# Normalisation, convolution, attention and feed-forward layers of a 512-token sequence model

A Trainium2 kernel in Tile, and a series of changes to it. Each change is traced through the code, then its result is given.

The activations live in eight tiles `x[k]` of 128 features by 512 tokens. Weights are loaded by `wdma_to` into three "wraw" buffers and split by `wsplit_to` into a high part (ScalarE) and a low part (VectorE), and `mm3` adds three matmuls per step into a PSUM bank. Generators such as `mt` and `mts` yield after each step; `run` then calls `tick`, which issues due entries of `delayed` and one entry of the queue `back`, so that other engines' work falls between the matmuls. A norm sums squares with `colsum`, takes `rsqrt` by Newton steps and broadcasts the result through `spread_a` and `spread_b`. Tiles of one tag share that tag's buffers, dependencies are tracked for every tile, and inside `manual_schedule` the printed order is the issue order.

## The inputs

The reference program's inputs, by name, type and shape:

~~~text
x: float32 [1, 512, 1024]
mem: float32 [1, 256, 1024]
g_mix: float32 [2, 1024]
w_in_a: float32 [1, 1024, 1792]
b_glu: float32 [1, 1536]
w_dw_a: float32 [1, 31, 768]
b_dw_a: float32 [1, 768]
ln_g: float32 [1, 768]
ln_b: float32 [1, 768]
g_kv: float32 [1024]
w_kvf: float32 [1024, 1548]
b_f: float32 [12]
w_in_b: float32 [1, 1024, 1024]
g_mem: float32 [1024]
w_mem_kv: float32 [2, 1024, 512]
w_out: float32 [2, 1024, 1024]
g_ffn: float32 [2, 1024]
w_up: float32 [2, 1024, 5632]
w_dw_f: float32 [2, 3, 5632]
b_dw_f: float32 [2, 5632]
w_down: float32 [2, 2816, 1024]
g_final: float32 [1024]
w_in_2: float32 [2, 1024, 2816]
w_out_2: float32 [2, 1024, 1024]
pre_g_2: float32 [2, 1024]
post_g_2: float32 [2, 1024]
ln_a_g_2: float32 [2, 512]
ln_a_b_2: float32 [2, 512]
spatial_w_2: float32 [2, 8, 128, 128]
spatial_b_2: float32 [2, 8, 128]
q_norm_g_2: float32 [2, 64]
k_norm_g_2: float32 [2, 64]
~~~

## The kernel

This version passes the check below. Parts that the changes do not touch are left out, as marked.

~~~python
from collections import deque
from contextlib import ExitStack
import concourse.bass as bass
import concourse.tile as tile
from concourse import mybir
from concourse._compat import with_exitstack
F32 = mybir.dt.float32
F32R = mybir.dt.float32r
I32 = mybir.dt.int32
AF = mybir.ActivationFunctionType
ALU = mybir.AluOpType
AX = mybir.AxisListType
ENG = mybir.EngineType
S = 512
D = 1024
KD = 8
MEM = 256
DFF = 2816
NP = DFF // 128
CH = 768
TAPS = 31
STEPS = 6
TAP0 = 4 * STEPS
NT = TAPS - TAP0
VW = S + 32
VAW = 256 + 12
RMS_EPS = 1e-6
LN_EPS = 1e-5
GROUPS = [list(range(0, 6)), list(range(6, 12)), list(range(12, 17)), list(range(17, 22))]
# ... lines 30 to 42 left out
    def add(*names, cols=1024):
        plan.extend((n, cols) for n in names)
# ... lines 45 to 79 left out
PLAN, OFFS, WTOTAL = weight_plan()
ORDER = [n for n, _ in PLAN]
PCOLS = [
    ("g_mix", 16), ("b_glu", 12), ("w_dw_a", 6 * NT), ("b_dw_a", 6), ("ln_g", 6), ("ln_b", 6),
    ("g_kv", 8), ("b_f", 1), ("fq", 3), ("fk", 3), ("g_mem", 8), ("g_ffn", 16), ("w_dw_f", 2 * 44 * 3), ("b_dw_f", 88),
    ("g_final", 8), ("pre_g", 16), ("post_g", 16), ("qn", 2), ("kn", 2), ("onehot", 12), ("sel", 2),
    ("lng2", 8), ("lnb2", 8),
]
# ... lines 88 to 91 left out
PTOTAL = _at
OPB = 34
YB = 16
FOXS = (3,)
WRAW = 3
WLO = 3
WHI = 4
THB = 4
GF = 2
WARM = 16
VB = 3
SUBS = 4
NHT = 3
NPRE = 0
TURN = 4
@with_exitstack
def two_blocks_kernel(ctx: ExitStack, tc: tile.TileContext, xT, memT, wflat, params, ident_d, mask_d,
                      rope, sbrow, pgrow, out):
    nc = tc.nc
    V, A, G, T = nc.vector, nc.scalar, nc.gpsimd, nc.tensor
    gp = ctx.enter_context(tc.tile_pool(name="gp", bufs=1))
    pp = ctx.enter_context(tc.tile_pool(name="pp", bufs=1, space=bass.MemoryType.PSUM))
    def op(dt=F32R, n="op"):
        return gp.tile([128, 512], dt, tag="op", name=n, bufs=OPB)
    def ps(tag, bufs):
        return pp.tile([128, 512], F32, tag=tag, name=tag, bufs=bufs)
    def ps_mm():
        return ps("mm", 4)
    def ps_s():
        return ps("s", 2)
    def ps_t():
        return ps("t", 2)
    def small(shape, n, bufs=4):
        return gp.tile(shape, F32, tag=n, name=n, bufs=bufs)
    prm = gp.tile([128, PTOTAL], F32, name="prm")
    gmix = gp.tile([128, 16], F32, name="gmix")
    ident = gp.tile([128, 128], F32, name="ident")
    identr = gp.tile([128, 128], F32R, name="identr")
    maskr = gp.tile([128, 128], F32R, name="maskr")
    mraw = op(F32, "mraw")[:, :128]
    ones = gp.tile([128, 128], F32, name="ones")
    onesr = gp.tile([128, 128], F32R, name="onesr")
    gfp = gp.tile([128, 8], F32, name="gfp")
    qg8 = gp.tile([128, 2], F32, name="qg8")
    x = [gp.tile([128, S], F32, name=f"x{k}") for k in range(KD)]
    def P(name, i=0, w=1):
        if name == "g_mix":
            return gmix[:, i:i + w]
        o = POFF[name][0] + i
        return prm[:, o:o + w]
    def tt(o, a, b, f):
        V.tensor_tensor(out=o, in0=a, in1=b, op=f)
    def stt(o, a, s, b, f0, f1):
        V.scalar_tensor_tensor(out=o, in0=a, scalar=s, in1=b, op0=f0, op1=f1)
    def ts(o, a, s1, f0, s2=None, f1=None):
        if f1 is None:
            V.tensor_scalar(out=o, in0=a, scalar1=s1, scalar2=None, op0=f0)
        else:
            V.tensor_scalar(out=o, in0=a, scalar1=s1, scalar2=s2, op0=f0, op1=f1)
    def act(o, a, f, **k):
        A.activation(out=o, in_=a, func=f, **k)
    def f32(ap):
        return ap.bitcast(F32)
    def mm(o, l, r, start, stop):
        T.matmul(out=o, lhsT=l, rhs=r, start=start, stop=stop)
    def mm3(o, lh, ll, rh, rl, start, stop):
        mm(o, lh, rh, start, False)
        mm(o, lh, rl, False, False)
        mm(o, ll, rh, False, stop)
    clock = [0]
    delayed = []
    back = deque()
    def later(n, fn):
        delayed.append((clock[0] + n, fn))
    def tick():
        clock[0] += 1
        while delayed and min(d[0] for d in delayed) <= clock[0]:
            i = min(range(len(delayed)), key=lambda j: delayed[j][0])
            delayed.pop(i)[1]()
        if back:
            back.popleft()()
    def flush():
        while delayed:
            i = min(range(len(delayed)), key=lambda j: delayed[j][0])
            delayed.pop(i)[1]()
    def drain():
        while back or delayed:
            tick()
    def run(gen, n=None):
        for _ in gen:
            tick()
            if n is not None:
                n -= 1
                if n == 0:
                    return False
        return True
    def chain(gens):
        for g in gens:
            yield from g
    def split(src, hi, lo, n=0):
        A.copy(hi, src)
        if n:
            later(n, lambda: tt(lo, src, f32(hi), ALU.subtract))
        else:
            tt(lo, src, f32(hi), ALU.subtract)
    def split_scaled(src, s, hi, lo, n=0):
        act(hi, src, AF.Copy, scale=s)
        if n:
# ... lines 200 to 204 left out
    def wdma_to(i):
        while wat["dma"] <= min(i, len(ORDER) - 1):
            n = wat["dma"]
            off, c = OFFS[ORDER[n]]
            raws[n] = gp.tile([128, 1024], F32, tag="wraw", name="wraw", bufs=WRAW)
            nc.sync.dma_start(out=raws[n][:, :c], in_=wflat[off:off + 128 * c].rearrange("(p c) -> p c", p=128))
            wat["dma"] += 1
    def wsplit_to(i):
        while wat["split"] <= min(i, len(ORDER) - 1):
            n = wat["split"]
            wdma_to(n)
            if ORDER[n][:2] in ("cd", "ws"):
                return
            c = OFFS[ORDER[n]][1]
            raw = raws.pop(n)
            hi = gp.tile([128, 1024], F32R, tag="whi", name="whi", bufs=WHI)
            lo = gp.tile([128, 1024], F32R, tag="wlo", name="wlo", bufs=WLO)
            split(raw[:, :c], hi[:, :c], lo[:, :c])
            parts[n] = hi, lo
            wat["split"] += 1
            wdma_to(n + 2)
    def raw_weights(name):
# ... lines 227 to 230 left out
        return raws.pop(i)
    def weights(name):
        i = ORDER.index(name)
        wsplit_to(i)
        return i, parts.pop(i)
    def mt(name, ops, evac, ks=None, ahead=2):
        i, (hi, lo) = weights(name)
        o = ps_mm()
        n = len(ops)
        w = ops[0][0].shape[-1]
        for e, k in enumerate(ks or range(n)):
            c = slice(k * 128, (k + 1) * 128)
            mm3(o[:, :w], hi[:, c], lo[:, c], ops[k][0], ops[k][1], e == 0, e == n - 1)
            if e == 1:
                wsplit_to(i + ahead)
            yield
        evac(o)
    def mts(names, ops, evacs):
        ws = []
        for n in names:
            i, w = weights(n)
            ws.append(w)
        os = [ps_mm() for _ in names]
        for k in range(KD):
            c = slice(k * 128, (k + 1) * 128)
            for (hi, lo), o in zip(ws, os):
                mm3(o, hi[:, c], lo[:, c], ops[k][0], ops[k][1], k == 0, k == KD - 1)
            yield
        wsplit_to(i + 2)
        for e, o in zip(evacs, os):
            e(o)
    def token_major(names, ops, width, per, evac, ahead=2):
        nb = ops[0][0].shape[-1] // 128
        os = [ps_mm() for _ in range(nb)]
# ... lines 265 to 276 left out
        for t in range(nb):
            evac(t, os[t])
    def token_blocks(names, ops, width, per, evac):
        ws = []
        for n in names:
# ... lines 282 to 295 left out
    def colsum(srcs, rhs, w=1):
        nb = srcs[0].shape[-1] // 128
        o = ps_t()
        ov = o[:, :nb * len(srcs) * w].rearrange("p (b s w) -> p b s w", b=nb, w=w)
        for s, src in enumerate(srcs):
            for b in range(nb):
                mm(ov[:, b, s, :], src[:, b * 128:(b + 1) * 128], rhs, True, True)
        return ov
    def rsqrt(o, v):
        n = v.shape[-1]
        i = gp.tile([128, 40], I32, tag="rsi", name="rsi", bufs=1)[:, :n]
        t = gp.tile([128, 40], F32, tag="rst", name="rst", bufs=1)[:, :n]
        ts(i, v.bitcast(I32), 1, ALU.logical_shift_right)
        ts(o.bitcast(I32), i, -1.0, ALU.mult, float(0x5F3759DF), ALU.add)
        for _ in range(3):
            tt(t, o, o, ALU.mult)
            stt(t, t, -0.5, v, ALU.mult, ALU.mult)
            stt(o, t, 1.5, o, ALU.add, ALU.mult)
    def spread_a(r, w=128):
        nb = r.shape[1]
        R = gp.tile([128, 4, 128], F32, tag="spread", name="spread", bufs=1)
        V.tensor_copy(R[:, :nb, :].rearrange("p b (g w) -> p b g w", w=w),
                      r.unsqueeze(3).to_broadcast([128, nb, 128 // w, w]))
        return R, nb
    def spread_b(Rn, dst):
        R, nb = Rn
        o = ps_t()
        for b in range(nb):
            T.transpose(out=o[:, b * 128:(b + 1) * 128], in_=R[:, b, :], identity=ident)
        A.copy(dst, o[:, :nb * 128])
    def rb_tile():
        return gp.tile([128, S], F32, tag="rb", name="rb", bufs=1)
    class Sq:
        def __init__(self, n=S, tag="ss"):
            self.ss = gp.tile([128, n], F32, tag=tag, name=tag, bufs=1)
            self.n = n
            self.first = True
        def add(self, src, n=0, **k):
# ... lines 334 to 337 left out
            q = gp.tile([128, S], F32, tag="sq", name="sq", bufs=2)[:, :self.n]
# ... lines 339 to 343 left out
    class Norm:
        def __init__(self, sq, d=D, eps=RMS_EPS):
            self.sq, self.d, self.eps = sq, d, eps
        def a(self):
            c = colsum([self.sq.ss], ones[:, 0:1])[:, :, 0, 0]
            n = c.shape[-1]
            v = small([128, 4], "var")
            self.r = small([128, 4], "rs4")
            ts(v[:, :n], c, 1.0 / self.d, ALU.mult, self.eps, ALU.add)
            rsqrt(self.r[:, :n], v[:, :n])
            self.R = spread_a(self.r[:, :n].unsqueeze(2))
        def b(self, dst=None):
            self.rb = rb_tile() if dst is None else dst
            spread_b(self.R, self.rb)
    def feed(k, gname, gi, sq=None, h=None, n=0):
        h = h or (op(), op())
        split_scaled(x[k], P(gname, gi + k), h[0], h[1], n)
        if sq is not None:
            sq.add(x[k], n)
        return h
    def residual(hs, sq, gname, gi):
        def done(m, o):
            tt(x[m], x[m], o, ALU.add)
            hs.append(feed(m, gname, gi, sq, None, 1))
        return done
    HALVES = ((slice(0, 64), slice(64, 128)), (slice(64, 128), slice(0, 64)))
    def stack_hi(src, tiles, dup):
        for hh, (r, o) in enumerate(HALVES):
            t = tiles[2 * hh] if dup else tiles[hh]
            A.copy(t[r], src[r])
            if dup:
                A.copy(t[o], src[r])
    def stack_lo(src, tiles, dup):
        for hh, (r, o) in enumerate(HALVES):
            if dup:
                h, l = tiles[2 * hh], tiles[2 * hh + 1]
                tt(l[r], src[r], f32(h[r]), ALU.subtract)
                A.copy(l[o], f32(l[r]))
            else:
                t = tiles[hh]
                tt(t[o], src[r], f32(t[r]), ALU.subtract)
    class Pair:
# ... lines 386 to 407 left out
        def exps(self, hh, i):
            nk = self.nks[i]
            p = self.wp.tile([128, nk], F32, tag=f"p{i}", name=f"p{i}", bufs=3)
            self.p[hh][i] = p
            c = 4 * hh + i
            act(p, self.s[:, :nk], AF.Exp, bias=self.nm, scale=self.scale(hh, i) if self.scale else 1.0,
                accum_out=self.sums[:, c:c + 1])
        def first(self, j):
            return next(i for i, nk in enumerate(self.nks) if nk > j * 128)
        def turn(self, hh, j):
            i0 = self.first(j)
            self.t[hh] = ps_t()
            for i in range(i0, 4):
                T.transpose(out=self.t[hh][:, (i - i0) * 128:(i - i0 + 1) * 128],
                            in_=self.p[hh][i][:, j * 128:(j + 1) * 128], identity=ident)
        def turn_out(self, hh, j):
            w = (4 - self.first(j)) * 128
            th = self.wp.tile([128, S], F32, tag="th", name="th", bufs=THB)[:, :w]
# ... lines 426 to 441 left out
        def sums_b(self):
            self.rb = self.wp.tile([128, S], F32, tag="arb", name="arb", bufs=1)
            spread_b(self.R, self.rb)
        def finish(self):
            on = self.wp.tile([128, S], F32, tag="on", name="on", bufs=1)
            tt(on, self.o, self.rb, ALU.mult)
            self.sink(on)
    def attention(pairs, fill):
        for n in range(len(pairs) + 1):
            a = pairs[n] if n < len(pairs) else None
            b = pairs[n - 1] if n else None
            if a:
                a.begin()
            for g in range(8):
                hh, i = divmod(g, 4)
                if not a and g > b.nj:
                    break
                turn = b and g < b.nj
                if a:
                    a.scores(hh, i)
                if turn:
                    b.turn(0, g)
                    b.turn(1, g)
                if b and 0 < g <= b.nj:
                    b.product(g - 1)
                if a:
                    a.maxima(hh, i)
                if turn:
                    b.turn_out(0, g)
                    b.turn_out(1, g)
                if a:
                    a.exps(hh, i)
                if b and g == 0:
                    b.sums_a()
                if b and g == 1:
                    b.sums_b()
                fill(n, g)
                if b and g == b.nj:
                    b.finish()
# ... lines 481 to 490 left out
            def prep(p=p, t=t):
                qd = [qd_tile() for _ in range(4)]
                stack_hi(qs[t], qd, True)
                stack_lo(qs[t], qd, True)
                p.terms = [[(qd[2 * hh + a], ks[t][:, hh * 256:(hh + 1) * 256]) for a in range(2)]
                           for hh in range(2)]
# ... lines 497 to 500 left out
    wp0 = ln0.enter_context(tc.tile_pool(name="l0", bufs=1, reuse_waits="tile"))
    dp = ln0.enter_context(tc.tile_pool(name="dram", bufs=1, space=bass.MemoryType.DRAM))
    part = ExitStack()
    wp = part.enter_context(tc.tile_pool(name="l0a", bufs=1, reuse_waits="tile"))
# ... lines 505 to 516 left out
    for c in range(4):
# ... lines 518 to 520 left out
        mem_raw.append(m)
    sq = Sq()
    norm = Norm(sq)
    m_sq = Sq(MEM, "ss2")
    m_norm = Norm(m_sq)
    mem_ops = []
    mrb = wp0.tile([128, MEM], F32, name="mrb")
    def mem_feed(c):
        hi, lo = op(), op()
        for a in range(2):
            cs = slice(a * MEM, (a + 1) * MEM)
            m_sq.add(mem_raw[c][:, cs])
            split_scaled(mem_raw[c][:, cs], P("g_mem", 2 * c + a), hi[:, cs], lo[:, cs])
            mem_ops.append((hi[:, cs], lo[:, cs]))
    vc = []
    vs = op(F32, "vs")
    parked = []
    taps = deque()
    raws4 = {}
    def load(i):
        raws4[i] = wp0.tile([128, 4, VW - 4], F32, tag="vr", name="vr", bufs=3)
        for r in range(4):
            nc.gpsimd.dma_start(out=raws4[i][32 * r:32 * r + 32, :, :],
                                in_=parked[i].rearrange("(g c) n -> c g n", g=4)[:, :, r:r + VW - 4])
    def conv(i):
        w = raw_weights(f"cd.{i}")
        o = ps_mm()
        for t in range(STEPS):
            for g in range(4):
                c = (t * 4 + g) * 32
                mm(o[32 * g:32 * g + 32, :], w[:, c:c + 32], raws4[i][:, g, 4 * t:4 * t + S],
                   t == 0, t == STEPS - 1)
            yield
        tt(vc[i], o, vc[i], ALU.add)
        if i == 0:
            back.extend([centre_c, centre_a, centre_b, lambda: centred(0)])
            back.extend([lambda j=j: centred(j) for j in range(1, 6)])
        elif i < 5:
            back.append(lambda: moments(i))
    def last_taps(i, v):
        def tap(n):
            if n == 0:
                vc.append(op(F32, "vc"))
            y = vc[i]
            src, w = v[:, TAP0 + n:TAP0 + n + S], P("w_dw_a", i * NT + n)
            if n == 0:
                act(y, src, AF.Identity, scale=w, bias=P("b_dw_a", i))
            else:
                stt(y, src, w, y, ALU.mult, ALU.add)
        taps.extend([lambda n=n: tap(n) for n in range(NT)])
    centre = {}
    vq = Sq()
    def centre_c():
        centre["c"] = colsum([vc[0]], ones[:, 0:1])[:, :, 0, 0]
    def centre_a():
        mu = small([128, 4], "mu")
        ts(mu, centre["c"], 1.0 / 128, ALU.mult)
        centre["R"] = spread_a(mu.unsqueeze(2))
    def centre_b():
        centre["b"] = op(F32, "mub")
        spread_b(centre["R"], centre["b"])
    def centred(i):
        tt(vc[i], vc[i], centre["b"], ALU.subtract)
        if i == 0:
            moments(0)
    def moments(i):
        vq.add(vc[i])
        if i:
            tt(vs, vs if i > 1 else vc[0], vc[i], ALU.add)
    def gated(i, oa, og):
        v = wp0.tile([128, VW], F32, tag="v", name="v", bufs=VB)
        V.memset(v[:, :30], 0.0)
        V.memset(v[:, S + 30:], 0.0)
        g = wp0.tile([128, S], F32, tag="gg", name="gg", bufs=1)
# ... lines 595 to 598 left out
        d = dp.tile([128, VW], F32, tag="vd", name="vd", bufs=6)
# ... lines 600 to 605 left out
    with tc.manual_schedule():
# ... lines 607 to 622 left out
        for m, k in order + [(1, KD - 1)]:
# ... lines 624 to 627 left out
            if m == 0:
                if k + 3 < KD:
                    h.append(feed(k + 3, "g_mix", 0))
                if k > 2:
                    for _ in range(2):
                        if done < KD:
                            sq.add(x[done])
                            done += 1
        V.memset(ones, 1.0)
        A.copy(identr, ident)
        A.copy(maskr, mraw)
        A.copy(onesr, ones)
        tt(gfp, P("g_final", 0, 8), P("pre_g", 0, 8), ALU.mult)
        ts(qg8, P("qn", 0, 2), 0.125, ALU.mult)
        wsplit_to(3)
    pause = [lambda: None] * 5
    back.extend(pause[:4])
    back.append(norm.a)
    back.extend(pause)
    back.append(norm.b)
    back.append(lambda: gated(0, *hold))
    back.extend([lambda c=c: mem_feed(c) for c in range(4)])
    back.extend(pause + pause[:3])
    back.append(m_norm.a)
    back.extend(pause + pause[:2])
    back.append(lambda: m_norm.b(mrb))
    def gate(i):
        pair = []
        yield from mt(f"ga.{i}", h, pair.append)
        yield from mt(f"gg.{i}", h, pair.append)
        gated(i, *pair)
    with tc.manual_schedule():
        run(gate(1))
        run(gate(2))
    memk = [[], []]
    memv = [op(F32, "memv") for _ in range(2)]
    def mem_key(l):
        def evac(o):
            kf = wp0.tile([128, MEM], F32, tag="mkf", name="mkf", bufs=2)
            tt(kf, o[:, :MEM], mrb, ALU.mult)
            kt = op()
            memk[l].append(kt)
            t = [kt[:, :MEM], kt[:, MEM:]]
            later(28 * l, lambda: stack_hi(kf, t, False))
            later(28 * l + 1, lambda: stack_lo(kf, t, False))
        return evac
    def mem_value(l, ahead=2):
        def evac(t, o):
            cs = slice(t * 256, (t + 1) * 256)
            act(memv[l][:, cs], o[:, :256], AF.Copy, scale=m_norm.r[:, t:t + 1])
        return token_major([f"mv{l}.{c}" for c in range(2)], mem_ops, 256, 4, evac, ahead)
    def queries(to, alloc, nm):
        def evac(o):
            q = alloc()
            stt(q, o, 0.125, nm.rb, ALU.mult, ALU.mult)
            to.append(q)
        return evac
    qs = []
    to_q = queries(qs, lambda: wp0.tile([128, S], F32, tag="qm", name="qm", bufs=2), norm)
# ... lines 687 to 693 left out
    pairs[0].prep()
    gates = chain([gate(i) for i in range(3, 6)])
    def fill(n, s):
        if n == 0 and s == 4:
            pairs[1].prep()
        if taps:
            taps.popleft()()
        run(gates, GF)
    attention(pairs, fill)
    for _ in gates:
        if taps:
            taps.popleft()()
        tick()
    back.extend(taps)
    with tc.manual_schedule():
        for i in range(6):
            if 1 <= i < 4:
                load(i + 2)
            if i == 5:
                drain()
                first = ORDER.index("mk1.0")
                back.extend([lambda: wsplit_to(first), lambda: wsplit_to(first + 1)])
                act(small([128, 1], "ov"), ones[:, :1], AF.Silu)
            run(conv(i))
        moments(5)
        keys = chain([mt(f"mk1.{t}", mem_ops, mem_key(1), None, 0) for t in range(2)])
        run(keys, 8)
        c = colsum([vs, vq.ss], ones[:, 0:1])[:, :, :, 0]
        dm, var, r = (small([128, 4], n) for n in ("mu", "var", "rs4"))
        ts(dm, c[:, :, 0], 1.0 / CH, ALU.mult)
        R = spread_a(dm.unsqueeze(2))
        ts(var, c[:, :, 1], 1.0 / CH, ALU.mult)
        m2 = small([128, 4], "m2", 1)
        tt(m2, dm, dm, ALU.mult)
        tt(var, var, m2, ALU.subtract)
        ts(var, var, 0.0, ALU.max, LN_EPS, ALU.add)
        rsqrt(r, var)
        dmb = op(F32, "dmb")
        spread_b(R, dmb)
        R = spread_a(r.unsqueeze(2))
        for i in range(SUBS):
            G.tensor_tensor(out=vc[i], in0=vc[i], in1=dmb, op=ALU.subtract)
        wsplit_to(first + 3)
        run(keys, 8)
        lnb = rb_tile()
        spread_b(R, lnb)
        mixed = list(memo)
        hs, sq = [], Sq()
        done = residual(hs, sq, "g_ffn", 0)
        gen = mts(["o0.0", "o0.1"], mixed, [lambda o, m=m: done(m, o) for m in range(2)])
        def normed(i):
            if i >= SUBS:
                tt(vc[i], vc[i], dmb, ALU.subtract)
            stt(vc[i], vc[i], P("ln_g", i), lnb, ALU.mult, ALU.mult)
            act(vc[i], vc[i], AF.Silu, bias=P("ln_b", i))
            hl = op(), op()
            A.copy(hl[0], vc[i])
            mixed.append(hl)
        def normed_lo(i):
            hl = mixed[2 + i]
            tt(hl[1], vc[i], f32(hl[0]), ALU.subtract)
        wsplit_to(first + 4)
        normed(0)
        run(keys)
        run(gen, 2)
        mem1 = mem_value(1, 0)
        for i, n in enumerate((3, 3, 2, 4, 3, 1)):
            if i < 5:
                normed(i + 1)
            normed_lo(i)
            run(mem1, n)
            if i == 2:
                wsplit_to(first + 5)
            run(gen, 1)
        run(mem1)
    run(gen)
    part.close()
    ln0.close()
    def ffn(l, h, sq, done):
        with tc.tile_pool(name=f"ffn{l}", bufs=1, reuse_waits="tile") as wp:
            norm = Norm(sq)
            ops = {}
            ys = {}
            def half(i, hf, o):
                wn = ("ug", "uv")[hf]
                w = POFF["w_dw_f"][0] + (l * 44 + hf * NP + i) * 3
                u = wp.tile([128, S], F32, tag=wn, name=wn, bufs=2)
                y = wp.tile([128, S], F32, tag="y" + wn, name="y" + wn, bufs=2)
                tt(u, o, norm.rb, ALU.mult)
                act(y, u, AF.Copy, scale=prm[:, w + 2:w + 3])
                ys[i, hf] = y
                def taps():
                    stt(y[:, 1:], u[:, :S - 1], prm[:, w + 1:w + 2], y[:, 1:], ALU.mult, ALU.add)
# ... lines 787 to 791 left out
                    ops[i] = [wp.tile([128, S], F32R, tag="yop", name="yop", bufs=YB) for _ in range(2)]
# ... lines 793 to 821 left out
    with tc.tile_pool(name="l1", bufs=1, reuse_waits="tile") as wp:
        norm = Norm(sq1)
        qs, hold = [], []
        to_q = queries(qs, lambda: wp.tile([128, S], F32, tag="qm", name="qm", bufs=2), norm)
# ... lines 826 to 833 left out
        Q = []
# ... lines 835 to 840 left out
        def qd_tile():
            return wp.tile([128, S], F32R, tag="qd", name="qd", bufs=6)
# ... lines 843 to 845 left out
        def fill(n, s):
            if n == 0 and s == 4:
                pairs[1].prep()
            run(qgen, 2)
# ... lines 850 to 852 left out
        y = wp.tile([128, S], F32, tag="th", name="fy", bufs=THB)
        e = wp.tile([128, S], F32, tag="th", name="fe", bufs=THB)
        u = wp.tile([128, S], F32, tag="th", name="fu", bufs=THB)
        cum = wp.tile([128, S], F32, tag="th", name="fc", bufs=THB)
        ch = wp.tile([128, S], F32R, tag="p3", name="ch", bufs=3)
        st = wp.tile([128, S], F32, name="st")
        kx = [wp.tile([128, S], F32R, name=f"kx{i}") for i in range(4)]
        fr = gp.tile([128, 4, 128], F32, tag="spread", name="spread", bufs=1)
        V.memset(fr, 0.0)
        def gates():
            o = ps_t()
            for b in range(4):
# ... lines 865 to 888 left out
            def evac(t, o):
                if t % 2 == 0:
                    val[c][t // 2] = op(F32, "val")
                cs = slice((t % 2) * 256, (t % 2) * 256 + 256)
                act(val[c][t // 2][:, cs], o[:, :256], AF.Copy, scale=norm.r[:, t:t + 1])
                if c == 0:
                    ts(fr[:, t, :].rearrange("p (g w) -> p g w", w=16)[:, :, :12],
                       o[:, 256:VAW].unsqueeze(1).to_broadcast([128, 8, 12]), norm.r[:, t:t + 1], ALU.mult)
# ... lines 897 to 903 left out
        K = []
        def key(o):
            kf = wp.tile([128, S], F32, tag="qm", name="kf", bufs=2)
# ... lines 907 to 913 left out
        def fox(p):
# ... lines 915 to 921 left out
            def prep():
                ks = [wp.tile([128, S], F32R, tag="ks", name="ks", bufs=4) for _ in range(2)]
                kr = kx[2 * (p % 2):2 * (p % 2) + 2]
                stack_hi(K[p], ks, False)
                yield
                stack_lo(K[p], ks, False)
                for hh, (r, o) in enumerate(HALVES):
                    A.copy(kr[hh][r], f32(ks[hh][r]))
                yield
                yield
                yield
                qd = [qd_tile() for _ in range(4)]
                stack_hi(Q[p], qd, True)
                yield
                for hh, (r, o) in enumerate(HALVES):
                    l = qd[2 * hh + 1]
                    tt(l[r], Q[p][r], f32(qd[2 * hh][r]), ALU.subtract)
                    G.tensor_scalar(out=l[o], in0=st[o], scalar1=P("onehot", 2 * p + hh)[o], scalar2=1.0,
                                    op0=ALU.mult, op1=ALU.mult)
                yield
                pair.terms = [[(qd[2 * hh], ks[hh]), (qd[2 * hh + 1], kr[hh])] for hh in range(2)]
# ... lines 943 to 952 left out
        def fill(n, s):
            p = n + 1
            if s == 0 and p < 6:
                nexts[p] = pairs[p].prep()
            if run(kgen, 2 if s in FOXS and n < 5 else 1):
                if n >= 5 and len(outk) < 6:
                    outk.append(next(ogen))
                tick()
            if p in nexts:
                next(nexts[p], None)
# ... lines 963 to 976 left out
    class NormTwo:
        def a(self):
            c = colsum([sq1.ss, sq2.ss], ones[:, 0:1])[:, :, :, 0]
            v = small([128, 4], "var")
            rf = small([128, 4], "rs4")
            ts(v, c[:, :, 0], 1.0 / D, ALU.mult, RMS_EPS, ALU.add)
            rsqrt(rf, v)
            v = small([128, 4], "var")
            r = small([128, 4], "rs4")
            ts(v, c[:, :, 1], 1.0 / D, ALU.mult)
            tt(v, v, rf, ALU.mult)
            tt(v, v, rf, ALU.mult)
            ts(v, v, RMS_EPS, ALU.add)
            rsqrt(r, v)
            tt(r, r, rf, ALU.mult)
            self.r, self.rf = r, rf
            self.R = spread_a(r.unsqueeze(2))
        def b(self):
            self.rb = rb_tile()
            spread_b(self.R, self.rb)
            self.R = spread_a(self.rf.unsqueeze(2))
        def c(self):
            self.rbf = wp.tile([128, S], F32, name="rbf")
            spread_b(self.R, self.rbf)
    for l in range(2):
        with tc.tile_pool(name=f"b{l}", bufs=1, reuse_waits="tile") as wp:
            def work(tag, bufs=1, dt=F32):
                return wp.tile([128, S], dt, tag=tag, name=tag, bufs=bufs)
            cos, sin = work("cos"), work("sin")
            sbt = wp.tile([128, 4, 128], F32, name="sbt")
# ... lines 1007 to 1028 left out
            def squares(o):
                q = op(F32, "rsq")
                act(q, o, AF.Square)
                sqs.append(q)
            def key(o):
                raw = op(F32, "raw")
                act(raw, o, AF.Copy, scale=P("kn", l))
                squares(o)
                kraw.append(raw)
            def query(o):
                raw = op(F32, "raw")
                act(raw, o, AF.Copy, scale=qg8[:, l:l + 1])
                squares(o)
                back.extend(turned(raw, Qs, False))
            if l == 0:
                run(mt("bk0", h, key))
                flush()
                norm.a()
                for t in range(4):
                    run(mt(f"bq0.{t}", h, query))
                    if t == 0:
                        norm.b()
                    if t == 1:
                        norm.c()
            else:
                with tc.manual_schedule():
                    for m in range(8 - NHT, 8):
                        out_half(m, cuts[0])
                    turn = out_norm(cuts[0])
                    for m in range(8 - NHT, 8):
                        out_half(m, cuts[1])
                        if m == 8 - NHT:
                            turn()
                            update(0, cuts[0])
                    turn = out_norm(cuts[1])
                    ws = []
                    for n in ("bk1", "bq1.0", "bq1.1"):
                        ws.append(weights(n)[1])
                    os = [ps_mm() for _ in ws]
                    for cs in cuts:
                        for k in range(KD):
                            if k < KD - 1:
                                update(k + 1, cs)
                            update_lo(k, cs)
                            c = slice(k * 128, (k + 1) * 128)
                            for (hi, lo), o in zip(ws, os):
                                mm3(o[:, cs], hi[:, c], lo[:, c], h[k][0][:, cs], h[k][1][:, cs], k == 0, k == KD - 1)
                            if cs is cuts[0] and k == TURN:
                                turn()
                        if cs is cuts[0]:
                            update(0, cuts[1])
                wsplit_to(ORDER.index("bq1.1") + 2)
                for e, o in zip((key, query, query), os):
                    e(o)
                norm.a()
                run(mt(f"bq{l}.2", h, query))
                norm.b()
                run(mt(f"bq{l}.3", h, query))
            fac = small([128, 4, 10], "fac", 1)
            fr = small([128, 4, 10], "fr", 1)
            def head_norms():
                c = colsum(sqs, P("sel", 0, 2), 2)
                r2 = small([128, 4], "r2", 1)
                tt(r2, norm.r, norm.r, ALU.mult)
                ts(fac, c.rearrange("p b s w -> p b (s w)"), 1.0 / 64, ALU.mult)
                tt(fac, fac, r2.unsqueeze(2).to_broadcast([128, 4, 10]), ALU.mult)
                ts(fac, fac, RMS_EPS, ALU.add)
                rsqrt(fr.rearrange("p b s -> p (b s)"), fac.rearrange("p b s -> p (b s)"))
                tt(fac, fr, norm.r.unsqueeze(2).to_broadcast([128, 4, 10]), ALU.mult)
            def key_scale():
                R = spread_a(fac[:, :, 0:2], 64)
                f = work("sw", 2)
                def s1():
                    spread_b(R, f)
# ... lines 1103 to 1109 left out
            def gate_value(t, o):
                v = wp.tile([128, S], F32, tag=f"p{t}", name="va", bufs=3)
# ... lines 1112 to 1131 left out
            def attn_value(o):
                vt = work("vt")
                tt(vt, o, norm.rb, ALU.mult)
                def turn():
                    o = ps_t()
                    for b in range(4):
                        T.transpose(out=o[:, b * 128:(b + 1) * 128], in_=vt[:, b * 128:(b + 1) * 128], identity=ident)
                    vv.append(op(F32, "vv"))
                    A.copy(vv[0], o)
# ... lines 1141 to 1182 left out
                def evac(o):
                    u = work("u")
                    tt(u, o, norm.rb, ALU.mult)
                    tt(z[t], z[t], u, ALU.mult)
                return evac
            def gate_a(t):
                def evac(o):
                    g = work(f"g{t}") if t > 1 else work(("cos", "sin")[t])
                    tt(g, o, norm.rb, ALU.mult)
                    ga.append(g)
# ... lines 1193 to 1213 left out
            if l == 0:
                for k in range(KD):
                    back.append(lambda k=k: stt(x[k], x[k], P("g_final", k), norm.rbf, ALU.mult, ALU.mult))
            def fill(n, s):
                if run(jobs, 2):
                    tick()
                if n == 4 and s < 4:
                    if s == 0:
                        run(jobs)
                    finish_a(s)
            attention(pairs, fill)
            drain()
            kin = [4, 5, 6, 0, 1, 2, 3, 7]
            ops = ya + yb
            if l == 0:
                sq, sq1 = Sq(), Sq(tag="ss2")
                og, h = [], []
                def out_tile(m):
                    def evac(o):
                        g = op(F32, "og")
                        sq.add(o, 1)
                        act(g, o, AF.Copy, scale=P("post_g", m))
                        og.append(g)
                    return evac
                for m in range(8 - NHT):
                    run(mt(f"bo0.{m}", ops, out_tile(m), kin))
                flush()
                cuts = (slice(0, 256), slice(256, 512))
                ws = []
                for m in range(8 - NHT, 8):
                    i, w = weights(f"bo0.{m}")
                    ws.append(w)
                wsplit_to(i + NPRE)
                og.extend([op(F32, "og") for _ in range(NHT)])
                rb = rb_tile()
                def out_half(m, cs):
                    o = ps_mm()[:, :256]
                    hi, lo = ws[m - 8 + NHT]
                    for e, k in enumerate(kin):
                        c = slice(k * 128, (k + 1) * 128)
                        mm3(o, hi[:, c], lo[:, c], ops[k][0][:, cs], ops[k][1][:, cs], e == 0, e == KD - 1)
                        tick()
                    q = gp.tile([128, S], F32, tag="sq", name="sq", bufs=2)[:, :256]
                    act(q, o, AF.Square)
                    tt(sq.ss[:, cs], sq.ss[:, cs], q, ALU.add)
                    act(og[m][:, cs], o, AF.Copy, scale=P("post_g", m))
                def out_norm(cs):
                    class Half:
                        ss = sq.ss[:, cs]
                    norm = Norm(Half)
                    norm.a()
                    return lambda: norm.b(rb[:, cs])
                def update(k, cs):
                    if len(h) == k:
                        h.append((op(), op()))
                    tt(og[k][:, cs], og[k][:, cs], rb[:, cs], ALU.mult)
                    tt(x[k][:, cs], x[k][:, cs], og[k][:, cs], ALU.add)
                    act(h[k][0][:, cs], x[k][:, cs], AF.Copy, scale=P("pre_g", 8 + k))
                    ss = sq1.ss[:, cs]
                    if k == 0:
                        act(ss, x[k][:, cs], AF.Square)
                        return
                    q = gp.tile([128, S], F32, tag="sq", name="sq", bufs=2)[:, :256]
                    act(q, x[k][:, cs], AF.Square)
                    G.tensor_tensor(out=ss, in0=ss, in1=q, op=ALU.add)
                def update_lo(k, cs):
                    stt(h[k][1][:, cs], x[k][:, cs], P("pre_g", 8 + k), f32(h[k][0][:, cs]), ALU.mult, ALU.subtract)
                continue
            pg = [op(F32, "pg") for _ in range(2)]
            for hf in range(2):
                nc.sync.dma_start(out=pg[hf], in_=pgrow[:, hf * 512:(hf + 1) * 512])
                ts(pg[hf], pg[hf], -1.0 / 8192, ALU.mult)
            xt = [work(f"p{i % 4}", 3) for i in range(8)]
            for t in range(4):
                for hf in range(2):
                    o = ps_t()
                    for k in range(4):
                        T.transpose(out=o[:, k * 128:(k + 1) * 128], in_=x[4 * hf + k][:, t * 128:(t + 1) * 128],
                                    identity=ident)
                    A.copy(xt[2 * t + hf], o)
            og = [[None] * 2 for _ in range(4)]
            osq = small([128, 8], "osq", 1)
            def out_half(hf, t, o):
                c = 2 * t + hf
                j = gp.tile([128, S], F32, tag="sq", name="sq", bufs=2)
                act(j, o, AF.Square, accum_out=osq[:, c:c + 1])
                og[t][hf] = work("sw", 2) if hf else op(F32, "og")
                tt(og[t][hf], o, pg[hf], ALU.mult)
            def out_rows(t):
                r, q = small([128, 1], "or"), small([128, 1], "oq")
                v = osq[:, 2 * t + 1:2 * t + 2]
                ts(v, v, 1.0 / D, ALU.mult, osq[:, 2 * t:2 * t + 1], ALU.add)
                i = small([128, 1], "ov").bitcast(I32)
                ts(i, v.bitcast(I32), 1, ALU.logical_shift_right)
                ts(r.bitcast(I32), i, -1.0, ALU.mult, float(0x5F3759DF), ALU.add)
                for c in (3.0, 12.0, 768.0):
                    ts(q, r, r, ALU.mult, v, ALU.mult)
                    ts(r, q, c, ALU.subtract, r, ALU.mult)
                for hf in range(2):
                    g = og[t][hf]
                    stt(g, g, r, xt[2 * t + hf], ALU.mult, ALU.add)
                    nc.sync.dma_start(out=out[t * 128:(t + 1) * 128, hf * 512:(hf + 1) * 512], in_=g)
            ops = [ops[k] for k in kin]
            run(token_major([f"bo1.{c}" for c in range(4)], ops, 512, 2, lambda t, o: out_half(0, t, o)))
            ws = []
            for c in range(4):
                i = ORDER.index(f"bo1.{4 + c}")
                if i in parts:
                    hi, lo = parts.pop(i)
                    ws += [(hi[:, k * 512:(k + 1) * 512], lo[:, k * 512:(k + 1) * 512]) for k in range(2)]
                    continue
                wdma_to(i)
                raw = raws.pop(i)
                wdma_to(i + 2)
                for kk in range(2):
                    hl = op(), op()
                    split(raw[:, kk * 512:(kk + 1) * 512], hl[0], hl[1])
                    ws.append(hl)
            for t in range(4):
                ts(osq[:, 2 * t:2 * t + 1], osq[:, 2 * t:2 * t + 1], 1.0 / D, ALU.mult, RMS_EPS, ALU.add)
            with tc.manual_schedule():
                for t in range(4):
                    b = slice(t * 128, (t + 1) * 128)
                    o = ps_mm()
                    for k in range(KD):
                        mm3(o, ops[k][0][:, b], ops[k][1][:, b], ws[k][0], ws[k][1], k == 0, k == KD - 1)
                    out_half(1, t, o)
                    out_rows(t)
def _layout(inputs):
    import numpy as np
    a = {k: np.asarray(v) for k, v in inputs.items()}
# ... lines 1345 to 1424 left out
    p["b_f"] = np.tile(np.concatenate([a["b_f"], np.zeros(4, f)]), 8)[:, None]
    p["fq"] = np.tile(np.repeat(np.array([[1, 0, 0], [1, 0, 0], [0, 1, 0], [0, 0, 1]], f), 16, axis=0), (2, 1))
    p["fk"] = np.tile(np.repeat(np.array([[0, -1, 0], [0, 0, -1], [1, 0, 0], [1, 0, 0]], f), 16, axis=0), (2, 1))
# ... lines 1428 to 1450 left out
def kernel(**inputs):
# ... lines 1452 to 1458 left out
    for name, v in _layout(inputs).items():
        v = _np.ascontiguousarray(v)
        arrays[f"in_{name}_dram"] = v
        args.append(nc.dram_tensor(f"in_{name}_dram", v.shape, _mybir.dt.from_np(v.dtype), kind="ExternalInput").ap())
    args.append(nc.dram_tensor("out_0_dram", (S, D), _mybir.dt.float32, kind="ExternalOutput").ap())
# ... lines 1464 to 1468 left out
~~~

## The check

Each version is built for the chip and then run in the instruction-level simulator with its race detector on. The run must end, and the outputs must be finite and agree with the reference within bounds. A version can fail by a data race (a PSUM bank conflict among them), a semaphore race, a deadlock, NaN or inf, wrong values, a read of memory that it has not written, or a refusal by the build. The simulator fills memory that was never written with NaN and refuses most reads of bytes that still belong to an earlier tile. Tile gives a tile its slot at its first write; tiles of one tag take their slots in the order in which the code first writes them, while other ready work may be reordered; a deadlock over slots is found when the kernel is built.

## Change 1, to the kernel above

~~~diff
--- before.py
+++ after.py
@@ -1226,7 +1226,7 @@
             kin = [4, 5, 6, 0, 1, 2, 3, 7]
             ops = ya + yb
             if l == 0:
-                sq, sq1 = Sq(), Sq(tag="ss2")
+                sq, sq1 = Sq(), Sq()
                 og, h = [], []
                 def out_tile(m):
                     def evac(o):
~~~

The change gives the second accumulator, sq1, the default tag of Sq, so that sq.ss and sq1.ss share the one buffer of tag "ss" instead of using "ss" and "ss2". Two things are to be checked: whether every access to sq.ss in out_half and out_norm comes before the first write of sq1.ss in update, and whether sq1.ss keeps its slot until norm.a has read it.

In the block for `l == 1`, `update(0, cuts[0])` stands in the second `out_half` loop, in the trip `m == 8 - NHT`, which is m = 5. Its `act(ss, x[k][:, cs], AF.Square)` is the first write of `sq1.ss`. Trips 6 and 7 come after it, each with `tt(sq.ss[:, cs], sq.ss[:, cs], q, ALU.add)` on `cuts[1]`, and then `out_norm(cuts[1])` reads `sq.ss` in `colsum`. So two adds and a `colsum` follow that write. Disjoint columns do not help, because "ss" has one buffer and hands out whole tiles.

`manual_schedule` keeps the printed order, and the Trainium skill's page "TensorE: Matmul & The Clock Gate" calls ScalarE's queue strict FIFO. The ScalarE write waits for the slot. The slot is freed after the last `colsum`, which needs both adds. The adds need `q` from `act(q, o, AF.Square)`, and those two instructions stand behind the waiting write. The circle is closed.

`norm.a` after the block needs `sq1.ss`, so it cannot be issued either; no printed line of `l == 1` creates another `Sq`.

Verdict: it deadlocks.

Result: the version deadlocked.

~~~text
DeadlockException: Deadlock detected!
Tile wraw_11804 (needed by I-11805, InstDMACopy from kernel.py::210) is waiting for a slot of tag 'wraw' (without tag= or offset=, a tile's tag is its name) of pool 'gp' (bufs=3); all of that tag's slots are held by wraw_11521, wraw_11550, wraw_11798.
Tile ss_11367 (needed by I-11714, InstActivation from kernel.py::152) is waiting for a slot of tag 'ss' (without tag= or offset=, a tile's tag is its name) of pool 'gp' (bufs=1); all of that tag's slots are held by ss_11366.
If the tiles on a line above must be live at the same time, raise bufs= for their tag or give some of them another tag.
  line 1464, in kernel: with _tile.TileContext(nc) as tc:
~~~

## Change 2, to the kernel above

~~~diff
--- before.py
+++ after.py
@@ -101,9 +101,6 @@
 WARM = 16
 VB = 3
 SUBS = 4
-NHT = 3
-NPRE = 0
-TURN = 4
 @with_exitstack
 def two_blocks_kernel(ctx: ExitStack, tc: tile.TileContext, xT, memT, wflat, params, ident_d, mask_d,
                       rope, sbrow, pgrow, out):
@@ -1051,35 +1048,14 @@
                     if t == 1:
                         norm.c()
             else:
-                with tc.manual_schedule():
-                    for m in range(8 - NHT, 8):
-                        out_half(m, cuts[0])
-                    turn = out_norm(cuts[0])
-                    for m in range(8 - NHT, 8):
-                        out_half(m, cuts[1])
-                        if m == 8 - NHT:
-                            turn()
-                            update(0, cuts[0])
-                    turn = out_norm(cuts[1])
-                    ws = []
-                    for n in ("bk1", "bq1.0", "bq1.1"):
-                        ws.append(weights(n)[1])
-                    os = [ps_mm() for _ in ws]
-                    for cs in cuts:
-                        for k in range(KD):
-                            if k < KD - 1:
-                                update(k + 1, cs)
-                            update_lo(k, cs)
-                            c = slice(k * 128, (k + 1) * 128)
-                            for (hi, lo), o in zip(ws, os):
-                                mm3(o[:, cs], hi[:, c], lo[:, c], h[k][0][:, cs], h[k][1][:, cs], k == 0, k == KD - 1)
-                            if cs is cuts[0] and k == TURN:
-                                turn()
-                        if cs is cuts[0]:
-                            update(0, cuts[1])
-                wsplit_to(ORDER.index("bq1.1") + 2)
-                for e, o in zip((key, query, query), os):
-                    e(o)
+                gen = mts([f"bk{l}", f"bq{l}.0", f"bq{l}.1"], h, [key, query, query])
+                for k in range(KD + 1):
+                    if k < KD:
+                        update(k)
+                    if k:
+                        update_lo(k - 1)
+                        next(gen)
+                next(gen, None)
                 norm.a()
                 run(mt(f"bq{l}.2", h, query))
                 norm.b()
@@ -1226,7 +1202,7 @@
             kin = [4, 5, 6, 0, 1, 2, 3, 7]
             ops = ya + yb
             if l == 0:
-                sq, sq1 = Sq(), Sq(tag="ss2")
+                sq, sq1 = Sq(), Sq()
                 og, h = [], []
                 def out_tile(m):
                     def evac(o):
@@ -1235,49 +1211,20 @@
                         act(g, o, AF.Copy, scale=P("post_g", m))
                         og.append(g)
                     return evac
-                for m in range(8 - NHT):
+                for m in range(8):
                     run(mt(f"bo0.{m}", ops, out_tile(m), kin))
                 flush()
-                cuts = (slice(0, 256), slice(256, 512))
-                ws = []
-                for m in range(8 - NHT, 8):
-                    i, w = weights(f"bo0.{m}")
-                    ws.append(w)
-                wsplit_to(i + NPRE)
-                og.extend([op(F32, "og") for _ in range(NHT)])
-                rb = rb_tile()
-                def out_half(m, cs):
-                    o = ps_mm()[:, :256]
-                    hi, lo = ws[m - 8 + NHT]
-                    for e, k in enumerate(kin):
-                        c = slice(k * 128, (k + 1) * 128)
-                        mm3(o, hi[:, c], lo[:, c], ops[k][0][:, cs], ops[k][1][:, cs], e == 0, e == KD - 1)
-                        tick()
-                    q = gp.tile([128, S], F32, tag="sq", name="sq", bufs=2)[:, :256]
-                    act(q, o, AF.Square)
-                    tt(sq.ss[:, cs], sq.ss[:, cs], q, ALU.add)
-                    act(og[m][:, cs], o, AF.Copy, scale=P("post_g", m))
-                def out_norm(cs):
-                    class Half:
-                        ss = sq.ss[:, cs]
-                    norm = Norm(Half)
-                    norm.a()
-                    return lambda: norm.b(rb[:, cs])
-                def update(k, cs):
-                    if len(h) == k:
-                        h.append((op(), op()))
-                    tt(og[k][:, cs], og[k][:, cs], rb[:, cs], ALU.mult)
-                    tt(x[k][:, cs], x[k][:, cs], og[k][:, cs], ALU.add)
-                    act(h[k][0][:, cs], x[k][:, cs], AF.Copy, scale=P("pre_g", 8 + k))
-                    ss = sq1.ss[:, cs]
-                    if k == 0:
-                        act(ss, x[k][:, cs], AF.Square)
-                        return
-                    q = gp.tile([128, S], F32, tag="sq", name="sq", bufs=2)[:, :256]
-                    act(q, x[k][:, cs], AF.Square)
-                    G.tensor_tensor(out=ss, in0=ss, in1=q, op=ALU.add)
-                def update_lo(k, cs):
-                    stt(h[k][1][:, cs], x[k][:, cs], P("pre_g", 8 + k), f32(h[k][0][:, cs]), ALU.mult, ALU.subtract)
+                post = Norm(sq)
+                post.a()
+                post.b()
+                def update(k):
+                    tt(og[k], og[k], post.rb, ALU.mult)
+                    tt(x[k], x[k], og[k], ALU.add)
+                    h.append((op(), op()))
+                    act(h[k][0], x[k], AF.Copy, scale=P("pre_g", 8 + k))
+                def update_lo(k):
+                    stt(h[k][1], x[k], P("pre_g", 8 + k), f32(h[k][0]), ALU.mult, ALU.subtract)
+                    sq1.add(x[k])
                 continue
             pg = [op(F32, "pg") for _ in range(2)]
             for hf in range(2):
@@ -1297,7 +1244,7 @@
                 c = 2 * t + hf
                 j = gp.tile([128, S], F32, tag="sq", name="sq", bufs=2)
                 act(j, o, AF.Square, accum_out=osq[:, c:c + 1])
-                og[t][hf] = work("sw", 2) if hf else op(F32, "og")
+                og[t][hf] = op(F32, "og")
                 tt(og[t][hf], o, pg[hf], ALU.mult)
             def out_rows(t):
                 r, q = small([128, 1], "or"), small([128, 1], "oq")
~~~

The change replaces the two-half schedule between the blocks by full-width steps: eight mt calls, one post norm, and update and update_lo interleaved with mts. Two things are to be checked: whether sq.ss has its last read in post.a before sq1.add first writes the shared "ss" slot, and whether each next(gen) finds both tiles of the h entry it multiplies already written.

`out_tile` calls `sq.add(o, 1)` in each of the eight `mt` calls, and `flush()` issues whatever `later` still holds. `post.a()` follows, and its `colsum` is the last printed read of `sq.ss`; `post.b()` reads `self.R` and not `sq.ss`. `sq1.ss` is touched by `sq1.add(x[k])` in `update_lo`, which is first called under `l == 1`. The one "ss" buffer passes on in code order, and `post.a` needs nothing from `sq1`, so the wait for the slot ends.

`mts` is a generator that reads `ops[k]` only at step k, and its `ops` is the list `h` that `update` appends to. Trip 0 runs `update(0)` alone. Trip k runs `update(k)` while k < 8, then `update_lo(k - 1)`, then `next(gen)`, whose step multiplies `h[k - 1]`. The high tile was written one trip earlier by `act(h[k][0], ...)`, the low tile by the `stt` just issued. Trips 1 to 8 supply the eight steps, and `next(gen, None)` runs the three evacuations. The three accumulators take three of four "mm" banks.

Verdict: it passes the check.

Result: the version passed the check.

## Change 3, to the kernel above

~~~diff
--- before.py
+++ after.py
@@ -1051,7 +1051,7 @@
                     if t == 1:
                         norm.c()
             else:
-                with tc.manual_schedule():
+                if True:
                     for m in range(8 - NHT, 8):
                         out_half(m, cuts[0])
                     turn = out_norm(cuts[0])
~~~

The change takes the half-split start of the second block out of manual_schedule, leaving the order of those instructions to the scheduler. Two things are to be checked: whether the two column halves accumulated in each os bank stay separate groups when instructions may move, and whether the tiles of tags "mm", "sq", "op" and "spread" obtain their slots without a cyclic wait.

Each `os` tile is [128, 512] F32, one 2 KiB bank. Its columns 0:256 take eight steps with `start` at k = 0, then 256:512 do the same. The Trainium skill's page "PSUM — Partial Sum Buffer" says that such a start clears the written-bits of the whole bank and leaves the data. Accesses of one tensor in the same bank are serialized in code order, so all 24 matmuls of the first half precede the second start. Nothing accumulates into 0:256 afterwards, and the evacuations read both halves intact.

The six `out_half` banks have their last read inside their own call, before the three `os` tiles take "mm" slots. Each "sq" tile is consumed by the add that follows it. The first "spread" tile is read by `turn()` at m = 5, before `out_norm(cuts[1])` writes the second, which is read at `k == TURN`, before `norm.a()`. In "op", `og` and `h` need 24 of 34 slots, and `out_half` last reads its operands before `update(1, cuts[0])`. Every slot wait points to earlier code, so the earliest unissued instruction can always proceed.

Verdict: it passes the check.

Result: the version passed the check.
